# A change to a kernel

A Trainium2 kernel in Tile. Each change is traced through the code before it is run; then its result is given, and at the end why.

## The inputs

From the reference program:

~~~python
D_MODEL = 1024
BATCH = 1
SEQ = 256
DEPTH = 2
CHUNK = 64
MEM_LEN = 256
Q_BLOCK = 128
N_MIXERS = 2
DA_HEADS = 6
DA_HEAD_DIM = 64
DA_WIDTH = DA_HEADS * 2 * DA_HEAD_DIM
HG_HEADS = 6
HG_KEY_DIM = 128
HG_VAL_DIM = 128
HG_KEY_WIDTH = HG_HEADS * HG_KEY_DIM
HG_VAL_WIDTH = HG_HEADS * HG_VAL_DIM
MEM_HEADS = 4
MEM_HEAD_DIM = 64
MEM_WIDTH = MEM_HEADS * MEM_HEAD_DIM
MIX_WIDTH = DA_WIDTH + MEM_WIDTH
D_FF_DENSE = 2816
N_EXPERTS = 8
TOP_K = 2
D_FF_EXPERT = 3584
EPS = 1e-6
MASK_VALUE = -1e30
N_A = (DEPTH + 1) // 2
N_B = DEPTH // 2
kernel_name = "hybrid_diffattn_hgrn2_moe_trunk"
F32 = jnp.float32
_drawn_inputs = setup_inputs
def setup_inputs(seed: int = 0) -> dict:
    key = jax.random.key(seed)
    ks = iter(jax.random.split(key, 40))
    D = D_MODEL
    res = (2.0 * DEPTH) ** -0.5
    def nrm(shape, scale):
        return jax.random.normal(next(ks), shape, F32) * scale
    def gain(shape):
        return 1.0 + 0.02 * jax.random.normal(next(ks), shape, F32)
    return {
        "x": nrm((BATCH, SEQ, D), 1.0),
        "mem": nrm((BATCH, MEM_LEN, D), 1.0),
        "a_norm_mix": gain((N_A, D)),
        "a_w_in": nrm((N_A, D, 3 * DA_WIDTH + MEM_WIDTH), D ** -0.5),
        "a_lam_q1": nrm((N_A, DA_HEAD_DIM), 0.1),
        "a_lam_k1": nrm((N_A, DA_HEAD_DIM), 0.1),
        "a_lam_q2": nrm((N_A, DA_HEAD_DIM), 0.1),
        "a_lam_k2": nrm((N_A, DA_HEAD_DIM), 0.1),
        "a_subln": gain((N_A, 2 * DA_HEAD_DIM)),
        "a_mem_norm": gain((N_A, D)),
        "a_w_mem_kv": nrm((N_A, D, 2 * MEM_WIDTH), D ** -0.5),
        "a_w_out": nrm((N_A, MIX_WIDTH, D), MIX_WIDTH ** -0.5 * res),
        "b_norm_mix": gain((N_B, D)),
        "b_w_in": nrm((N_B, D, 2 * HG_KEY_WIDTH + 2 * HG_VAL_WIDTH + MEM_WIDTH), D ** -0.5),
        "b_lb_logits": nrm((N_B, HG_KEY_WIDTH), 0.5),
        "b_out_norm": gain((N_B, HG_VAL_DIM)),
        "b_mem_norm": gain((N_B, D)),
        "b_w_mem_kv": nrm((N_B, D, 2 * MEM_WIDTH), D ** -0.5),
        "b_w_out": nrm((N_B, HG_VAL_WIDTH + MEM_WIDTH, D), (HG_VAL_WIDTH + MEM_WIDTH) ** -0.5 * res),
        "dense_norm": gain((N_A, D)),
        "dense_w_gate_up": nrm((N_A, D, 2 * D_FF_DENSE), D ** -0.5),
        "dense_w_down": nrm((N_A, D_FF_DENSE, D), D_FF_DENSE ** -0.5 * res),
        "moe_norm": gain((N_B, D)),
        "moe_router": nrm((N_B, D, N_EXPERTS), D ** -0.5),
        "moe_w_gate_up": nrm((N_B, N_EXPERTS, D, 2 * D_FF_EXPERT), D ** -0.5),
        "moe_w_down": nrm((N_B, N_EXPERTS, D_FF_EXPERT, D), D_FF_EXPERT ** -0.5 * res),
        "final_norm": gain((D,)),
    }
def setup_inputs(seed=0):
    import zlib
    import numpy as np
    out = dict(_drawn_inputs(seed))
    spreads = {}
    factors = {'a_lam_k1': 3.43,
     'a_lam_q2': 3.707,
     'a_subln': 7.065,
     'a_mem_norm': 8.0,
     'b_norm_mix': 4.832,
     'b_out_norm': 24.296,
     'b_mem_norm': 27.337,
     'dense_norm': 4.795,
     'moe_norm': 11.164,
     'final_norm': 7.884}
    for name, (base, spread) in spreads.items():
        noise = np.random.default_rng([zlib.crc32(name.encode()), seed]).standard_normal(out[name].shape)
        drawn = base * np.exp(spread * noise) if base else spread * noise
        out[name] = __import__('jax').numpy.asarray(drawn.astype(out[name].dtype))
    for name, factor in factors.items():
        out[name] = (out[name] * factor).astype(out[name].dtype)
    return out
~~~

## The kernel

This version passes the check below. Parts that the changes do not touch are left out, as marked.

~~~python
import math
from contextlib import ExitStack
import numpy as np
import concourse.bass as bass
import concourse.tile as tile
from concourse import mybir
from concourse._compat import with_exitstack
F32 = mybir.dt.float32
F32R = mybir.dt.float32r
I32 = mybir.dt.int32
AF = mybir.ActivationFunctionType
ALU = mybir.AluOpType
AX = mybir.AxisListType
P = 128
D = 1024
S = 256
M = 256
KB = D // P
NH = 6
DW = 768
MH = 4
MD = 64
FFD = 2816
NE = 8
FFE = 3584
NJ = FFE // 512
CAP = 128
EPS = 1e-6
LAM0 = 0.8 - 0.6 * float(np.exp(-0.3 * 0))
SLOPES = [float(np.float32(2.0 ** (-8.0 * (i + 1) / NH))) for i in range(NH)]
BIG = 1e32
TINY = 2.0 ** -63
TW = 2048
C_ID, C_UP, C_ONE, C_IOTA, C_END = 0, 128, 256, 384, 512
T_DIST, T_END = 0, 384
R_SUB, R_ON, R_LAM, R_END = 0, 128, 256, 512
G_A, G_AM, G_D, G_B, G_BM, G_COLS = range(6)
RAW, RAW2, HL = 3, 8, 3
SB = 4
NT = 10 + 4 + 4 + 33 + 13 + 4
def _consts():
    c = np.zeros((P, C_END), np.float32)
    i = np.arange(P)
    c[:, C_ID:C_ID + P] = np.eye(P)
    c[:, C_UP:C_UP + P] = i[:, None] < i[None, :]
    c[:, C_ONE:C_ONE + P] = 1.0
    c[:, C_IOTA:C_IOTA + P] = i[None, :]
    t = np.zeros((P, T_END), np.float32)
    k = np.arange(S)
    for off, q0, nk in ((0, 0, 128), (128, 128, 256)):
        q = q0 + i
        d = np.abs(q[:, None] - k[None, :nk]).astype(np.float32)
        t[:, off:off + nk] = np.where(k[None, :nk] // 64 <= q[:, None] // 64, d, BIG)
    u = np.zeros((P, 9, P), np.float32)
    msk = np.zeros((P, 7, 64), np.int32)
    for l in range(8):
        b = 1 << l
        for tl in range(1 + (l == 7)):
            for col in range(P):
                g = tl * P + col
                mid = g // (2 * b) * (2 * b) + b
                tau = tl * P + i
                if g >= mid:
                    u[:, l + tl, col] = (tau >= mid) & (tau <= g)
                else:
                    u[:, l + tl, col] = (tau > g) & (tau < mid)
        if l < 7:
            n = np.arange(64)
            msk[:, l] = (i[:, None] // (2 * b) == n[None, :] // b) & (i[:, None] % (2 * b) < b)
    return c, t, u.reshape(P, 9 * P), msk.reshape(P, 7 * 64)
def _kb(w, c0, n=256):
    return w[:, c0:c0 + n].reshape(KB, P, n).transpose(1, 0, 2)
def _stream(i):
    out = []
    def add(a):
        out.append(np.ascontiguousarray(a).reshape(P, TW))
    aw, bw = i["a_w_in"][0], i["b_w_in"][0]
    kv = [i["a_w_mem_kv"][0], i["b_w_mem_kv"][0]]
# ... lines 79 to 87 stand in the diff
    for t in range(4):
        add(_kb(i["a_w_out"][0], 256 * t))
    gu, dn = i["dense_w_gate_up"][0], i["dense_w_down"][0]
    for f in range(FFD // 256):
        add(_kb(gu, 256 * f))
        add(_kb(gu, FFD + 256 * f))
        if f > 0:
            add(dn[256 * (f - 1):256 * f].reshape(2, P, D).transpose(1, 0, 2))
    add(dn[FFD - 256:].reshape(2, P, D).transpose(1, 0, 2))
    for c0 in (768, 1024, 1280, 2304, 2560, 2816, 3072, 0, 256, 512, 1536, 1792, 2048):
        add(_kb(bw, c0))
    for t in range(4):
        add(_kb(i["b_w_out"][0], 256 * t))
    gu, dn = i["moe_w_gate_up"][0], i["moe_w_down"][0]
    units = [(e, j) for e in range(NE) for j in range(NJ)]
    def down(e, j):
        for h in range(2):
            add(dn[e, 512 * j:512 * j + 512, 512 * h:512 * h + 512].reshape(4, P, 512).transpose(1, 0, 2))
    for e, j in units:
        for base in (0, FFE):
            for h in range(2):
                add(gu[e, 512 * h:512 * h + 512, base + 512 * j:base + 512 * j + 512].reshape(4, P, 512).transpose(1, 0, 2))
        down(e, j)
    return np.stack(out)
class Weights:
    def __init__(self, nc, wts, pool, order, side=None):
        self.nc, self.wts, self.order, self.side = nc, wts, order, side
        self.pool, self.more = pool, None
        self.loads = self.splits = self.used = self.turn = 0
        self.raw, self.ready, self.late = [], [], []
        self.limit = self.fine = len(order)
    def load(self, parts=1):
        if self.loads >= len(self.order):
            return
        if self.more is None or self.turn % (RAW + RAW2) < RAW:
            raw = self.pool.tile([P, TW], F32, tag="raw", bufs=RAW, name="raw")
        else:
            raw = self.more.tile([P, TW], F32, tag="raw2", bufs=RAW2, name="raw2")
        self.turn += 1
        w = TW // parts
        self.raw.append(raw)
        src = self.wts[self.order[self.loads]]
        self.loads += 1
        return [lambda c=c: self.nc.sync.dma_start(raw[:, c:c + w], src[:, c:c + w]) for c in range(0, TW, w)]
    def cut(self, n):
        return 1 if n < self.fine else 2 if n < len(self.order) - 1 else 4
    def issue(self):
        for dma in self.load(self.cut(self.loads)) or ():
            dma()
    def pieces(self, parts):
        while self.loads <= self.splits:
            self.issue()
        raw = self.raw.pop(0)
        hi = self.pool.tile([P, TW], F32R, tag="hi", bufs=HL, name="hi")
        lo = self.pool.tile([P, TW], F32R, tag="lo", bufs=HL, name="lo")
        self.splits += 1
        self.ready.append((hi, lo))
        w = TW // parts
        def first(c):
            self.nc.scalar.activation(hi[:, c:c + w], raw[:, c:c + w], AF.Copy)
        def rest(c):
            self.nc.vector.tensor_tensor(out=lo[:, c:c + w], in0=raw[:, c:c + w], in1=hi[:, c:c + w].bitcast(F32), op=ALU.subtract)
# ... lines 150 to 152 left out
    def split(self, parts=1):
        if self.splits >= len(self.order):
            return
        for first, rest in self.pieces(parts):
            first()
            if self.side is not None and parts == 1:
                self.late.append(rest)
                self.side.after(3, self.catch_up)
            else:
                rest()
# ... lines 163 to 165 left out
    def next(self, held=0):
        while self.splits < min(self.used - held + HL, self.limit):
            self.split(self.cut(self.splits))
# ... lines 169 to 174 left out
        self.todo, self.n, self.at, self.base = [], 0, 0, 0
    def phase(self):
        self.base = self.at
    def add(self, pos, fn, *args):
        self.after(self.base + pos - self.at, fn, *args)
# ... lines 180 to 193 left out
def trunk(ctx, tc, xT_in, memT_in, wts, gcols, grows, rows, lbl, router, cst_in, tab_in, u_in, msk_in, out):
    nc = tc.nc
    V, A, T, G = nc.vector, nc.scalar, nc.tensor, nc.gpsimd
# ... lines 197 to 199 left out
    wp = ctx.enter_context(pool("wp", "left"))
# ... lines 201 to 205 left out
    def pb():
        return ps.tile([P, 512], F32, tag="b", bufs=2, name="pb")
    def pc():
        return ps.tile([P, 512], F32, tag="c", bufs=3, name="pc")
    side = Side()
    W = Weights(nc, wts, wp, list(range(NT + NE * NJ * 6)), side)
# ... lines 212 to 218 left out
    W.order[NT:] = moe_order
    def mm3(o, sh, sl, mh, ml, first, last):
        T.matmul(o, lhsT=sh, rhs=mh, start=first, stop=False)
        T.matmul(o, lhsT=sh, rhs=ml, start=False, stop=False)
        T.matmul(o, lhsT=sl, rhs=mh, start=False, stop=last)
    def split(hi, lo, src):
        A.activation(hi, src, AF.Copy)
        V.tensor_tensor(out=lo, in0=src, in1=hi.bitcast(F32), op=ALU.subtract)
    def v2(o):
        return o.rearrange("p (a b) -> p a b", a=2)
    def rstd_of(ss, n, width):
        m = main.tile([P, 4], F32, name="meansq", bufs=4)
        r = main.tile([P, 4], F32, name="rstd", bufs=8)
        V.tensor_scalar(m[:, :width], ss, 1.0 / n, EPS, op0=ALU.mult, op1=ALU.add)
        G.tensor_tensor(out=r[:, :width], in0=m[:, :width], in1=nhalf[:, :width], op=ALU.pow)
        return r
    def scaled_blocks(hi, lo, xT, gi, ks):
        for k in ks:
            gk = gc[:, gi * KB + k:gi * KB + k + 1]
            A.activation(hi[:, k], xT[:, k], AF.Copy, scale=gk)
            V.scalar_tensor_tensor(lo[:, k], xT[:, k], gk, hi[:, k].bitcast(F32), op0=ALU.mult, op1=ALU.subtract)
    class Norm:
        def __init__(self):
            self.sq = {}
        def square(self, xT, ks):
            n = ks[0] // 2
            self.sq[n] = t1.tile([P, 2, S], F32, name="sq", bufs=3)
            A.activation(self.sq[n], xT[:, ks[0]:ks[0] + 2], AF.Square)
        def sum(self, ks):
            n = ks[0] // 2
            if n:
                V.tensor_tensor(out=self.sq[n], in0=self.sq[n], in1=self.sq[n - 1], op=ALU.add)
        def reduce(self):
            self.o = pc()
            for h in range(2):
                for i in range(2):
                    T.matmul(self.o[:, i:i + 1], lhsT=self.sq[KB // 2 - 1][:, h, i * P:(i + 1) * P], rhs=one,
                             start=h == 0 and i == 0, stop=h == 1 and i == 1)
        def rsqrt(self):
            self.r = rstd_of(self.o[:, 0:2], D, 2)
        def diag(self):
            self.dg = t1.tile([P, 2, P], F32, name="dg")
            for i in range(2):
                V.tensor_scalar(self.dg[:, i], ident, self.r[:, i:i + 1], None, op0=ALU.mult)
        def spread(self):
            o = pc()
            T.matmul(o[:, :S], lhsT=cst[:, C_ONE:C_ONE + P], rhs=self.dg.rearrange("p a b -> p (a b)"), start=True, stop=True)
            self.row = t1.tile([P, S], F32, name="row", bufs=2)
            A.activation(self.row, o[:, :S], AF.Copy)
        def blocks(self, at, xT, ks):
            side.after(at, self.square, xT, ks)
            side.after(at + 2, self.sum, ks)
        def plan(self, at, diag=5, spread=7):
            for d, fn in ((0, self.reduce), (2, self.rsqrt), (diag, self.diag), (spread, self.spread)):
                side.after(at + d, fn)
    def hilo():
        return (main.tile([P, KB, S], F32R, tag="hh", name="hh"), main.tile([P, KB, S], F32R, tag="hl", name="hl"))
    ALLK = tuple(range(KB))
    def group(o, act, w, tok, b, ks, first, last):
        hh, hl = act
        wh, wl = w
        for n, k in enumerate(ks):
# ... lines 281 to 288 left out
    def taken(held=0):
        return tuple(t.rearrange("p (k n) -> p k n", k=KB) for t in W.next(held))
    def product(act, tok):
        w = taken()
        o = v2(pa())
        for b in range(2):
            group(o, act, w, tok, b, ALLK, True, True)
        return o
    def products_staged(act, tok, stages, n):
        ws = [taken(m) for m in range(n)]
        os = [v2(pa()) for _ in range(n)]
        for m, ks in enumerate(stages):
# ... lines 301 to 304 left out
    def times_row(dst, o, row):
        V.tensor_tensor(out=dst, in0=o, in1=row.unsqueeze(1).to_broadcast([P, 2, S]), op=ALU.mult)
    def times_col(dst, o, r):
        for i in range(2):
            A.activation(dst[:, i], o[:, i], AF.Copy, scale=r[:, i:i + 1])
    def transposed(hi, lo, m, k2):
        o = pc()
        for k in range(2):
            for i in range(2):
                c = (2 * k2 + k) * P
                T.transpose(out=o[:, k * S + i * P:k * S + i * P + P], in_=m[:, i, c:c + P], identity=ident)
        split(hi[:, 2 * k2:2 * k2 + 2].rearrange("p a b -> p (a b)"),
              lo[:, 2 * k2:2 * k2 + 2].rearrange("p a b -> p (a b)"), o)
    class Softmax:
# ... lines 319 to 326 left out
        def exps(self):
            self.r = self.pl.tile([P, 4], F32, name="sm", bufs=4)
            n = 0
            for src in self.srcs:
                for m in range(src.shape[1]):
                    A.activation(self.s[:, n], src[:, m], AF.Exp, bias=self.mx[:, n:n + 1], scale=self.scale,
                                 accum_out=self.r[:, n:n + 1])
# ... lines 334 to 336 left out
    class MemAttention(Softmax):
        def __init__(self, pl, nb, banks, i, mixed):
            self.pl, self.nb, self.banks, self.i, self.mixed, self.pT, self.om = pl, nb, banks, i, mixed, {}, {}
        def scores(self, qm, km):
            i = self.i
            self.o = [self.banks(), self.banks()]
            for h2 in range(2):
                for hh in range(2):
                    rs = slice(hh * MD, hh * MD + MD)
                    T.matmul(self.o[hh][:, h2 * M:(h2 + 1) * M], lhsT=qm[rs, h2, i * P:(i + 1) * P], rhs=km[rs, h2],
                             start=True, stop=True)
        def maximum(self):
            s = self.pl.tile([P, MH, M], F32, tag="s", bufs=self.nb, name="sm_s")
            self.maxima(self.pl, s, [v2(self.o[0]), v2(self.o[1])], MD ** -0.5)
        def turn(self, hh):
            pt = pc()
            for h2 in range(2):
                for m in range(2):
                    n = h2 * 2 + m
                    T.transpose(out=pt[:, n * P:(n + 1) * P], in_=self.s[:, hh * 2 + h2, m * P:(m + 1) * P], identity=ident)
            self.pT[hh] = self.pl.tile([P, 4, P], F32, name="pT", bufs=2)
            A.activation(self.pT[hh].rearrange("p a b -> p (a b)"), pt, AF.Copy)
        def values(self, hh, vm):
            om = pc()
            for h2 in range(2):
                h = h2 * 2 + hh
                for m in range(2):
                    T.matmul(om[:, h2 * MD:(h2 + 1) * MD], lhsT=self.pT[hh][:, h2 * 2 + m], rhs=vm[:, m, h * MD:(h + 1) * MD],
                             start=m == 0, stop=m == 1)
            self.om[hh] = om
        def scaled(self, hh):
            V.tensor_tensor(out=self.mixed[:, self.i, DW:].rearrange("p (h2 hh d) -> p h2 hh d", h2=2, hh=2)[:, :, hh],
                            in0=self.om[hh][:, :P].rearrange("p (h d) -> p h d", h=2),
                            in1=self.r[:, 2 * hh:2 * hh + 2].unsqueeze(2).to_broadcast([P, 2, MD]), op=ALU.mult)
        def plan(self, at, qm, km, vm):
            side.add(at, self.scores, qm, km)
            side.add(at + 2, self.maximum)
            side.add(at + 5, self.exps)
            side.add(at + 9, self.invert)
            for hh in range(2):
                side.add(at + 9 + 2 * hh, self.turn, hh)
                side.add(at + 12 + 2 * hh, self.values, hh, vm)
                side.add(at + 13 + 2 * hh, self.scaled, hh)
    t1s = ExitStack()
    t1 = t1s.enter_context(pool("t1", "right"))
    gc = keep.tile([P, G_COLS * KB], F32, name="gc")
    xT = main.tile([P, KB, S], F32, tag="xT", name="xT")
    cst = keep.tile([P, C_END], F32, name="cst")
    rw = t1.tile([P, R_END], F32, name="rw")
    ident = cst[:, C_ID:C_ID + P]
    nhalf = keep.tile([P, 4], F32, name="nhalf")
    V.memset(nhalf, -0.5)
    ready = keep.tile([P, 1], F32, name="ready")
    A.activation(ready, nhalf[:, 0:1], AF.Exp)
    one = keep.tile([P, 1], F32, name="one")
    V.memset(one, 1.0)
    memT = keep.tile([P, KB, S], F32, tag="x", name="memT")
    nc.sync.dma_start(gc, gcols)
    with pool("ta", "right") as ta:
        tab = ta.tile([P, T_END], F32, name="tab")
        for h, dma in enumerate(W.load(4)):
            nc.sync.dma_start(xT[:, 2 * h:2 * h + 2], xT_in[:, 2 * h:2 * h + 2])
            dma()
        for n in range(2):
            for dma in W.load(4):
                dma()
        nc.sync.dma_start(cst, cst_in)
        act = hilo()
        for q, (first, rest) in enumerate(W.pieces(4)):
# ... lines 406 to 424 stand in the diff
        qT = ta.tile([P, 6, S], F32, name="qT")
        kT = ta.tile([P, 6, S], F32, name="kT")
        vt = ta.tile([P, 2, DW], F32, name="vt")
        qm = ta.tile([P, 2, S], F32, name="qm")
        mixed = t1.tile([P, 2, D], F32, tag="mixed", name="mixed")
        def scalars():
            ljunk = ta.tile([P, 64], F32, name="ljunk")
            for n in range(2):
                a = rw[:, R_LAM + n * 128:R_LAM + n * 128 + 64]
                b = rw[:, R_LAM + n * 128 + 64:R_LAM + n * 128 + 128]
                V.scalar_tensor_tensor(ljunk, a, 1.0, b, op0=ALU.mult, op1=ALU.mult, accum_out=lam[:, n:n + 1])
            A.activation(lam[:, 0:2], lam[:, 0:2], AF.Exp)
            V.scalar_tensor_tensor(lam[:, 2:3], lam[:, 1:2], -LAM0, lam[:, 0:1], op0=ALU.add, op1=ALU.subtract)
            V.tensor_scalar(sub, rw[:, R_SUB:R_SUB + P], 1.0 - LAM0, None, op0=ALU.mult)
        def lower():
            V.tensor_tensor(out=lb[:, 0], in0=lg, in1=lg, op=ALU.subtract)
            A.activation(lb[:, 0], lb[:, 0], AF.Exp)
            V.reciprocal(out=lb[:, 1], in_=lb[:, 0])
            V.tensor_tensor(out=lb[:, 0], in0=lb[:, 0], in1=lb[:, 1], op=ALU.mult)
            V.tensor_tensor(out=lb[:, 1], in0=lb[:, 0], in1=lb[:, 0], op=ALU.subtract)
            V.tensor_scalar(lb[:, 2], lb[:, 1], -1.0, 1.0, op0=ALU.mult, op1=ALU.add)
        class DiffAttention(Softmax):
            def __init__(self, t, i):
                self.t, self.i, self.nk = t, i, P * (i + 1)
            def scores(self):
                t, i, nk = self.t, self.i, self.nk
                self.o = [pb(), pb()]
                for h in range(2):
                    c = slice(h * nk, h * nk + nk)
                    for m in range(2):
                        rs = slice(m * 64, m * 64 + 64)
                        T.matmul(self.o[m][:, c], lhsT=qT[rs, 2 * t + h, i * P:(i + 1) * P], rhs=kT[rs, 2 * t + h, :nk],
                                 start=True, stop=True)
            def biased(self):
                t, i, nk = self.t, self.i, self.nk
                tb = tab[:, 0:128] if i == 0 else tab[:, 128:384]
                s = ta.tile([P, 4, S], F32, tag="s", bufs=SB, name="s")[:, :, :nk]
                for h in range(2):
                    for m in range(2):
                        V.scalar_tensor_tensor(s[:, 2 * h + m], tb, -8.0 * SLOPES[2 * t + h],
                                               self.o[m][:, h * nk:h * nk + nk], op0=ALU.mult, op1=ALU.add)
                self.maxima(ta, s, [s], 0.125)
            def combine(self):
                s, r = self.s, self.r
                self.invert()
                rl = ta.tile([P, 4], F32, name="rl", bufs=2)
                V.tensor_scalar(rl, r, lam[:, 2:3], None, op0=ALU.mult)
                for h in range(2):
                    V.tensor_scalar(s[:, 2 * h + 1], s[:, 2 * h + 1], rl[:, 2 * h + 1:2 * h + 2], None, op0=ALU.mult)
                    V.scalar_tensor_tensor(s[:, 2 * h], s[:, 2 * h], r[:, 2 * h:2 * h + 1], s[:, 2 * h + 1],
                                           op0=ALU.mult, op1=ALU.add)
            def turn(self):
                i, nk = self.i, self.nk
                pt = pc()
                for h in range(2):
                    for k in range(i + 1):
                        n = h * (i + 1) + k
                        T.transpose(out=pt[:, n * P:(n + 1) * P], in_=self.s[:, 2 * h, k * P:(k + 1) * P], identity=ident)
                self.aT = ta.tile([P, 2 * i + 2, P], F32, name=f"aT{i}", bufs=3)
# ... lines 484 to 505 stand in the diff
                for pos, fn in ((p, self.scores), (p + 2, self.biased), (p + 5 + 2 * i, self.exps),
                                (p + 9 + 3 * i, self.combine), (p + 12 + 4 * i, self.turn), (v, self.values),
                                (v + 3, self.rms), (v + 6, self.norm)):
                    side.add(pos, fn)
        ma = [None, None]
        kmv = [[kp.tile([P, 2, M], F32, name=f"{c}{n}") for c in ("km", "vm")] for n, kp in ((0, ta), (1, t1))]
        def mem_scaled(n, ks):
            if ma[n] is None:
# ... lines 514 to 531 stand in the diff
            times_row((qT, kT)[n % 2][:, n // 2 * 2:n // 2 * 2 + 2], os[n] if n < 3 else product(act, False), nx.row)
# ... lines 533 to 544 stand in the diff
    with pool("td", "right") as td:
        nd = Norm()
        act = (td.tile([P, KB, S], F32R, name="dh"), td.tile([P, KB, S], F32R, name="dl"))
        def residual(t, o):
            ks = (2 * t, 2 * t + 1)
            V.tensor_tensor(out=xT[:, ks[0]:ks[0] + 2], in0=o, in1=xT[:, ks[0]:ks[0] + 2], op=ALU.add)
            scaled_blocks(*act, xT, G_D, ks)
            nd.blocks(1, xT, ks)
        os = products_staged(oact, False, ((0, 1, 2, 3), (6, 7), (4, 5)), 1)
        for t in range(4):
            residual(t, os[t] if t < 1 else product(oact, False))
        side.phase()
        nd.plan(7, 4, 8)
        def ff(first=False):
            sg = td.tile([P, 2, S], F32, name="sg", bufs=2)
            if first:
                og, ou = products_staged(act, False, ((0, 1, 2, 3, 4, 5), (6, 7)), 2)
                times_row(sg, og, nd.row)
                A.activation(sg, sg, AF.Silu)
            else:
                times_row(sg, product(act, False), nd.row)
                side.after(2, A.activation, sg, sg, AF.Silu)
                ou = product(act, False)
            up = td.tile([P, 2, S], F32, name="up", bufs=2)
            times_row(up, ou, nd.row)
            V.tensor_tensor(out=up, in0=up, in1=sg, op=ALU.mult)
            ah = td.tile([P, 2, S], F32R, name="ah", bufs=2)
            al = td.tile([P, 2, S], F32R, name="al", bufs=2)
            split(ah, al, up)
            return ah, al
        def ff_down(n, a):
            wh, wl = (t.rearrange("p (f n) -> p f n", f=2) for t in W.next())
            last = n == FFD // 256 - 1
            for c in range(KB):
                for f in range(2):
                    mm3(acc[c // 2][:, c % 2 * S:(c % 2 + 1) * S], wh[:, f, c * P:(c + 1) * P], wl[:, f, c * P:(c + 1) * P],
                        a[0][:, f], a[1][:, f], n == 0 and f == 0 and c % 2 == 0, last and f == 1 and c % 2 == 1)
                side.tick()
                if last and c % 2:
                    settle(c // 2)
        act_b = hilo()
        nb = Norm()
        def settle(c):
            ks = (2 * c, 2 * c + 1)
            sl = xT[:, 2 * c:2 * c + 2]
            V.tensor_tensor(out=sl, in0=v2(acc[c]), in1=sl, op=ALU.add)
            scaled_blocks(*act_b, xT, G_B, ks)
            nb.blocks(8 - c, xT, ks)
        prev = ff(True)
        acc = [pb(), pb(), pc(), pc()]
        for n in range(1, FFD // 256):
            cur = ff()
            ff_down(n - 1, prev)
            prev = cur
        ff_down(FFD // 256 - 1, prev)
        act = act_b
        side.phase()
        nb.plan(14, 4, 8)
    with pool("th", "right") as th:
        uc = th.tile([P, 9, P], F32R, name="uc")
        G.dma_start(uc, u_in.rearrange("p (l t) -> p l t", l=9))
        msk = th.tile([P, 7, 64], I32, name="msk")
# ... lines 607 to 610 left out
        qm = th.tile([P, 2, S], F32, name="qm")
# ... lines 612 to 615 left out
        def forget(t, o):
            fz = th.tile([P, 2, S], F32, name="fz")
            times_row(fz, o, nb.row)
            sl = slice(2 * t, 2 * t + 2)
            def gates():
                A.activation(sig[:, sl], fz, AF.Sigmoid)
                A.activation(kT[:, sl], fz, AF.Sigmoid, scale=-1.0)
# ... lines 623 to 628 left out
        def output_gate(t, o):
            for i in range(2):
                A.activation(gs[:, i, 2 * t:2 * t + 2].rearrange("p h t -> p (h t)"), o[:, i], AF.Sigmoid,
# ... lines 632 to 641 left out
        def logs():
            for h in range(NH):
                A.activation(sig[:, h], sig[:, h], AF.Ln, bias=lb[:, 1, h:h + 1], scale=lb[:, 2, h:h + 1])
        def turn_logs(h2):
            o = pc()
# ... lines 647 to 650 left out
            split(fh[:, :, 2 * h2:2 * h2 + 2], fl[:, :, 2 * h2:2 * h2 + 2], o.rearrange("p (i h t) -> p i h t", i=2, h=2))
        def turn_x(i, k4):
            o = pc()
            for k in range(4):
                T.transpose(out=o[:, k * P:(k + 1) * P], in_=xT[:, 4 * k4 + k, i * P:(i + 1) * P], identity=ident)
            A.activation(x[:, i, k4 * 512:(k4 + 1) * 512], o, AF.Copy)
        class Hgrn:
# ... lines 658 to 660 left out
            def decay(self, n):
                if n == 0:
                    self.e = [main.tile([P, 4, 2, 2, P], F32, tag="xT", name="e0")]
# ... lines 664 to 667 left out
                o = pb()
                for c0, c1, l0 in ((0, 4, 0),) if l4 == 0 else (((0, 4, 4),) if i == 0 else ((0, 3, 4), (3, 4, 8))):
                    rhs = uc[:, l0:l0 + c1 - c0].rearrange("p l t -> p (l t)")
                    ov = o[:, c0 * P:c1 * P]
                    T.matmul(ov, lhsT=fh[:, i, h], rhs=rhs, start=True, stop=False)
                    T.matmul(ov, lhsT=fl[:, i, h], rhs=rhs, start=False, stop=True)
                A.activation(self.e[l4][:, :, hh, i], o.rearrange("p (l t) -> p l t", l=4), AF.Exp)
            def qk(self):
                return (t[:, 2 * self.g:2 * self.g + 2].rearrange("p h t -> p (h t)") for t in (qT, kT))
            def diagonal(self):
                q2, k2 = self.qk()
                self.at = th.tile([P, 4, P], F32, name="att", bufs=2)
                o = pc()
                for n in range(4):
                    T.matmul(o[:, n * P:(n + 1) * P], lhsT=k2[:, n * P:(n + 1) * P], rhs=q2[:, n * P:(n + 1) * P],
# ... lines 683 to 685 left out
            def decayed(self, l):
                b = 1 << l
                q2, k2 = self.qk()
# ... lines 689 to 695 left out
                V.tensor_tensor(out=part(z, 0), in0=part(k2, 0), in1=part(el, 0), op=ALU.mult)
                self.z[l] = z, za
            def level(self, l):
                z, za = self.z[l]
                self.o[l] = o = pc()
# ... lines 701 to 708 left out
            def merge(self, l):
# ... lines 710 to 715 left out
                else:
                    self.a7 = th.tile([P, 2, P], F32, name="a7")
                    A.activation(self.a7, v2(o[:, :2 * P]), AF.Copy)
            def outer(self):
                o = self.ov = pc()
                for hh in range(2):
                    h = 2 * self.g + hh
                    vh = [vt[:, i, h * P:(h + 1) * P] for i in range(2)]
# ... lines 724 to 727 left out
                self.ss = th.tile([P, 4], F32, name="ss4", bufs=2)
                junk = t1.tile([P, P], F32, tag="dg", name="junk")
                for n in range(4):
                    A.activation(junk, o[:, n * P:(n + 1) * P], AF.Square, accum_out=self.ss[:, n:n + 1])
            def rms(self):
                self.r = rstd_of(self.ss, P, 4)
            def norm(self):
                for n in range(4):
                    i, h = n // 2, 2 * self.g + n % 2
                    V.scalar_tensor_tensor(mixed[:, i, h * P:(h + 1) * P], self.ov[:, n * P:(n + 1) * P], self.r[:, n:n + 1],
                                           gs[:, i, h], op0=ALU.mult, op1=ALU.mult)
            def plan(self, at, step, out_at):
                for n in range(8):
                    side.add(at + n, self.decay, n)
                side.add(at + 5, self.diagonal)
                for l in range(8):
                    p0 = at + 7 + int(step * l)
                    side.add(p0, self.decayed, l)
                    side.add(p0 + 2, self.level, l)
                    side.add(p0 + 3, self.merge, l)
                side.add(out_at, self.outer)
                side.add(out_at + 2, self.rms)
                side.add(out_at + 5, self.norm)
# ... lines 751 to 759 left out
        for g, (p0, v0) in enumerate(((62, 90), (75, 98), (88, 109))):
            hg[g].plan(p0, 1.4, v0)
        first, second = products_staged(act, False, ((0, 1, 2, 3), (4, 5), (6, 7)), 2)
        third = product(act, False)
# ... lines 764 to 767 left out
        mixed = t1.tile([P, 2, D], F32, tag="mixed", name="mixed")
        gs = th.tile([P, 2, NH, P], F32, name="gs")
        for t in range(3):
            output_gate(t, product(act, True))
        times_row(qm, product(act, False), nb.row)
        for i in range(2):
            MemAttention(th, 2, pa, i, mixed).plan(57 + 8 * i, qm, *kmv[1])
        for t in range(3):
            times_row(qT[:, 2 * t:2 * t + 2], product(act, False), nb.row)
        vt = th.tile([P, 2, DW], F32, tag="sg", name="vt")
        for t in range(3):
            times_col(vt[:, :, t * 256:(t + 1) * 256], product(act, True), nb.r)
        side.run(side.base + 107)
        oact = hilo()
        for k2 in (3, 0, 1):
            transposed(*oact, mixed, k2)
# ... lines 784 to 789 left out
        transposed(*oact, mixed, 2)
# ... lines 791 to 794 left out
    W.more = ctx.enter_context(pool("raw2", "right"))
    W.turn = RAW
    for _ in range(RAW2):
        W.issue()
    xgh = main.tile([P, 2, D], F32R, tag="xT", name="xgh")
    xgl = mo.tile([P, 2, D], F32R, name="xgl")
    ss = mo.tile([P, 2, 4], F32, name="ss8")
    o_lg = pb()
# ... lines 803 to 807 left out
    A.activation(count_by.rearrange("p a b -> p (a b)"), cst[:, C_UP:C_UP + 2 * P], AF.Copy)
# ... lines 809 to 812 left out
        V.tensor_tensor(out=xs, in0=o[:, ts_], in1=xs, op=ALU.add)
        xg = scaled[t, tb] = mo.tile([P, 2, 256], F32, tag="ahm", name="xg", bufs=3)
        V.tensor_tensor(out=xg[:, ts_], in0=xs, in1=grow[:, cs_].unsqueeze(1).to_broadcast([P, len(tb), 256]), op=ALU.mult)
    def route_turn(t, tb):
        o = pc()
# ... lines 818 to 823 left out
        A.activation(xgT[:, :, ts_], o.rearrange("p (k i n) -> p k i n", k=2, i=2)[:, :, ts_], AF.Copy)
        turned[t, tb] = xgT
    def route_split(t, tb):
        cs_ = slice(t * 256, (t + 1) * 256)
        ts_ = slice(tb[0], tb[-1] + 1)
        split(xgh[:, ts_, cs_], xgl[:, ts_, cs_], scaled[t, tb][:, ts_])
# ... lines 830 to 835 left out
    def squares(t):
        cs_ = slice(t * 256, (t + 1) * 256)
        junk = mo.tile([P, 512], F32, tag="sgm", bufs=2, name="junk")[:, :256]
        for i in range(2):
            A.activation(junk, x[:, i, cs_], AF.Square, accum_out=ss[:, i, t:t + 1])
    turned, scaled = {}, {}
    for t in range(4):
# ... lines 843 to 846 left out
        elif t < 3:
            o = product(oact, True)
# ... lines 849 to 864 left out
    W.split()
# ... lines 866 to 874 left out
    V.tensor_tensor(out=eq, in0=lj, in1=le, op=ALU.is_equal)
    V.tensor_tensor(out=gt, in0=lj, in1=le, op=ALU.is_gt)
    V.tensor_tensor(out=eq, in0=eq, in1=low.unsqueeze(1).to_broadcast([P, 2, NE, NE]), op=ALU.mult)
    V.tensor_tensor(out=gt, in0=gt, in1=eq, op=ALU.add)
    V.tensor_reduce(out=rank, in_=gt, axis=AX.X, op=ALU.add)
    V.tensor_scalar(sel_r, rank, 1.5, None, op0=ALU.is_lt)
    o = pc()
# ... lines 882 to 887 left out
    class Gather:
        def __init__(self, e, pos, cr):
            self.e, self.pos, self.cr = e, pos, cr
        def onehot(self):
# ... lines 892 to 894 left out
            self.x = main.tile([P, 2, KB, P], F32R, tag="hh" if self.e % 2 == 0 else "hl", name="xs")
            self.t = {}
        def rows(self, q):
            o = pc()
# ... lines 899 to 903 left out
            A.activation(self.t[q], o[:, :256], AF.Copy)
        def turn(self, q):
            o = pc()
            for k in range(2):
                T.transpose(out=o[:, k * P:(k + 1) * P], in_=self.t[q][:, k * P:(k + 1) * P], identity=ident)
            split(self.x[:, 0, 2 * q:2 * q + 2].rearrange("p a b -> p (a b)"),
# ... lines 910 to 915 left out
        def scales(self):
            o = pc()
# ... lines 918 to 923 left out
            A.activation(self.gT, v2(o[:, :2 * P]), AF.Copy)
            self.cs = mo.tile([P, 2], F32, name="cs", bufs=2)
            A.activation(self.cs, o[:, 2 * P:2 * P + 2], AF.Copy)
# ... lines 927 to 933 left out
    W.catch_up()
# ... lines 935 to 937 left out
    o2 = pc()
# ... lines 939 to 941 left out
    V.tensor_reduce(out=s2, in_=ss, axis=AX.X, op=ALU.add)
    rx = rstd_of(s2, D, 2)
    mx = mo.tile([P, 2], F32, name="mxm")
    V.tensor_reduce(out=mx, in_=lg, axis=AX.X, op=ALU.max)
    comb = mo.tile([P, 2, NE], F32, name="comb")
    den = mo.tile([P, 2], F32, name="den")
    V.tensor_tensor(out=comb, in0=lg, in1=mx.unsqueeze(2).to_broadcast([P, 2, NE]), op=ALU.subtract)
    for i in range(2):
        A.activation(comb[:, i], comb[:, i], AF.Exp, scale=rx[:, i:i + 1])
    V.tensor_tensor(out=comb, in0=comb, in1=sel, op=ALU.mult)
    V.tensor_reduce(out=den, in_=comb, axis=AX.X, op=ALU.add)
    V.reciprocal(out=den, in_=den)
    V.tensor_tensor(out=den, in0=den, in1=rx[:, 0:2], op=ALU.mult)
    V.tensor_tensor(out=cr[:, :, :, 0], in0=comb, in1=den.unsqueeze(2).to_broadcast([P, 2, NE]), op=ALU.mult)
    V.tensor_tensor(out=cr[:, :, :, 1], in0=sel, in1=rx[:, 0:2].unsqueeze(2).to_broadcast([P, 2, NE]), op=ALU.mult)
    most = mo.tile([P, 1], F32, name="most")
    mosti = mo.tile([P, 1], I32, name="mosti")
    V.tensor_reduce(out=most, in_=o2[:, :NE], axis=AX.X, op=ALU.max)
# ... lines 960 to 964 left out
    class Unit:
# ... lines 966 to 971 left out
        def silu(self):
            self.sg = mo.tile([P, 512], F32, name="sgm", bufs=2)
            A.activation(self.sg, self.og, AF.Silu, scale=self.ga.cs[:, 1:2])
# ... lines 975 to 980 left out
        def turn(self):
            o = pc()
# ... lines 983 to 985 left out
            split(*(t.rearrange("p a b -> p (a b)") for t in self.a), o)
        def down(self, c, w):
            if self.j == 0:
                self.y.append(pb())
# ... lines 990 to 993 left out
    class Scatter:
        def __init__(self, ga, y):
            self.ga, self.y, self.s = ga, y, {}
        def split(self, c):
            self.s[c] = mo.tile([P, 512], F32R, tag="ahm", bufs=3, name="yh"), mo.tile([P, 512], F32R, tag="alm", bufs=3, name="yl")
            split(*self.s[c], self.y[c])
        def add(self, c, i):
            yh, yl = self.s[c]
            o = pc()
            T.matmul(o, lhsT=self.ga.gT[:, i], rhs=yh, start=True, stop=False)
            T.matmul(o, lhsT=self.ga.gT[:, i], rhs=yl, start=False, stop=True)
            sl = x[:, i, c * 512:(c + 1) * 512]
            V.tensor_tensor(out=sl, in0=o, in1=sl, op=ALU.add)
        def split_half(self, n):
            self.s[2 + n] = yh, yl = tuple(mo.tile([P, 512], F32R, tag=t, bufs=3, name="y2")[:, :256] for t in ("ahm", "alm"))
            split(yh, yl, self.y[1][:, n * 256:n * 256 + 256])
        def add_half(self, n):
            yh, yl = self.s[2 + n]
            o = v2(pc())
# ... lines 1013 to 1018 left out
    def squares_of(c, w, n):
        junk = mo.tile([P, 512], F32, tag="sgm", bufs=2, name="junk")[:, :w]
        for i in range(2):
            if n < 2:
                A.activation(junk, x[:, i, c:c + w], AF.Square, accum_out=ssf[:, i, n:n + 1])
            else:
                V.scalar_tensor_tensor(junk, x[:, i, c:c + w], 1.0, x[:, i, c:c + w], op0=ALU.mult, op1=ALU.mult,
                                       accum_out=ssf[:, i, n:n + 1])
    def experts(W, pos, cr, ga):
        prev, scat = None, None
        for e in range(NE):
            y = []
            gn = Gather(e + 1, pos, cr) if e + 1 < NE else None
            for j in range(NJ):
                u = Unit(ga, j, y)
                last = e == NE - 1 and j == NJ - 1
                if last:
                    W.limit -= 3
                if gn is not None and j == 3:
                    gn.onehot()
                for h in range(2):
                    u.gate(h, W.next())
# ... lines 1041 to 1050 left out
                for h in range(2):
                    u.up(h, W.next())
# ... lines 1053 to 1057 left out
                if last:
                    W.limit += 1
                if prev is not None:
                    for c in range(2):
                        prev.down(c, W.next())
                        if last and c == 0:
                            u.turn()
                            W.limit += 2
                        if prev.j == NJ - 1:
                            if c == 0:
                                scat = Scatter(prev.ga, prev.y)
                            scat.split(c)
# ... lines 1070 to 1074 left out
        prev.down(0, W.next())
        scat = Scatter(prev.ga, prev.y)
        scat.split(0)
        prev.down(1, W.next())
# ... lines 1079 to 1086 left out
    W.side = None
    W.fine = len(W.order) - 8
    grow = mo.tile([P, D], F32, name="grow")
    nc.sync.dma_start(grow, bass.AP(tensor=grows.tensor, offset=grows.offset + D, ap=[[0, P], [1, D]]))
    experts(W, pos, cr, g0)
# ... lines 1092 to 1094 left out
        V.tensor_scalar(pos, pos, float(CAP), None, op0=ALU.subtract)
# ... lines 1096 to 1100 left out
    res = main.tile([P, 2, D], F32, tag="xT", name="res")
    s2 = mo.tile([P, 2], F32, name="s2")
    V.tensor_reduce(out=s2, in_=ssf, axis=AX.X, op=ALU.add)
# ... lines 1104 to 1109 left out
def kernel(**inputs):
# ... lines 1111 to 1115 left out
    arrays = {
        "xT": f(i["x"][0].T.reshape(KB, P, S).transpose(1, 0, 2)),
        "memT": f(i["mem"][0].T.reshape(KB, P, S).transpose(1, 0, 2)),
        "wts": _stream(i),
        "gcols": np.concatenate([i[n][0].reshape(KB, P).T for n in ("a_norm_mix", "a_mem_norm", "dense_norm", "b_norm_mix",
# ... lines 1121 to 1125 left out
        "router": f(i["moe_router"][0].reshape(KB, P, NE).transpose(1, 0, 2)),
# ... lines 1127 to 1136 left out
~~~

## The check

Each version is built for the chip and then run in the instruction-level simulator with its race detector on. The run must end, and the outputs must be finite and agree with the reference within bounds. A version can fail by a data race, a semaphore race, a deadlock, NaN or inf, wrong values, a read of memory that it has not written, or a refusal by the build. The simulator fills memory that was never written with NaN and refuses most reads of bytes that still belong to an earlier tile. Tile gives a tile its slot at its first write; tiles of one tag take their slots in the order in which the code first writes them, while other ready work may be reordered; a deadlock over slots is found when the kernel is built.

## Change 1, to the kernel above

~~~diff
--- before.py
+++ after.py
@@ -79,9 +79,11 @@
     for t in range(3):
         add(_kb(aw, 256 * t))
         add(_kb(aw, 768 + 256 * t))
+    add(_kb(aw, 1536))
+    add(_kb(aw, 2304))
     for t in range(2):
         add(_kb(kv[0], 256 * t))
-    for c0 in (2304, 1536, 1792, 2048):
+    for c0 in (1792, 2048):
         add(_kb(aw, c0))
     for t in range(2):
         add(_kb(kv[1], 256 * t))
@@ -406,19 +408,19 @@
             scaled_blocks(*act, xT, G_A, (2 * q, 2 * q + 1))
             first()
             rest()
+        W.split(4)
         nc.sync.dma_start(tab, tab_in)
         nc.sync.dma_start(rw, bass.AP(tensor=rows.tensor, offset=rows.offset, ap=[[0, P], [1, R_END]]))
+        nx, nm = Norm(), Norm()
+        for k in range(0, KB, 2):
+            nx.square(xT, (k, k + 1))
+            nx.sum((k, k + 1))
+        W.split(4)
         nc.sync.dma_start(memT, memT_in)
         lg = t1.tile([P, NH], F32, name="lg")
         nc.sync.dma_start(lg, lbl)
         wr = keep.tile([P, KB, NE], F32, name="wr")
         nc.sync.dma_start(wr, router)
-        W.split(4)
-        nx, nm = Norm(), Norm()
-        for k in range(0, KB, 2):
-            nx.square(xT, (k, k + 1))
-            nx.sum((k, k + 1))
-        W.split(4)
         lam = ta.tile([P, 4], F32, name="lam")
         lb = t1.tile([P, 3, NH], F32, name="lb")
         sub = ta.tile([P, P], F32, name="sub")
@@ -484,22 +486,24 @@
                 A.activation(self.aT, pt[:, :2 * nk].rearrange("p (a b) -> p a b", a=2 * i + 2), AF.Copy)
             def values(self):
                 t, i = self.t, self.i
-                self.o = pc()
+                o = pc()
                 for h in range(2):
                     c = (2 * t + h) * P
                     for k in range(i + 1):
-                        T.matmul(self.o[:, h * P:(h + 1) * P], lhsT=self.aT[:, h * (i + 1) + k], rhs=vt[:, k, c:c + P],
+                        T.matmul(o[:, h * P:(h + 1) * P], lhsT=self.aT[:, h * (i + 1) + k], rhs=vt[:, k, c:c + P],
                                  start=k == 0, stop=k == i)
+                self.ov = ta.tile([P, 2 * P], F32, name="ov", bufs=3)
+                A.activation(self.ov, o[:, :2 * P], AF.Copy)
                 self.ss = ta.tile([P, 2], F32, name="ss2", bufs=3)
                 junk = ta.tile([P, P], F32, name="junk")
                 for h in range(2):
-                    A.activation(junk, self.o[:, h * P:(h + 1) * P], AF.Square, accum_out=self.ss[:, h:h + 1])
+                    A.activation(junk, self.ov[:, h * P:(h + 1) * P], AF.Square, accum_out=self.ss[:, h:h + 1])
             def rms(self):
                 self.r2 = rstd_of(self.ss, P, 2)
             def norm(self):
                 t, i = self.t, self.i
                 for h in range(2):
-                    V.scalar_tensor_tensor(mixed[:, i, (2 * t + h) * P:(2 * t + h + 1) * P], self.o[:, h * P:(h + 1) * P],
+                    V.scalar_tensor_tensor(mixed[:, i, (2 * t + h) * P:(2 * t + h + 1) * P], self.ov[:, h * P:(h + 1) * P],
                                            self.r2[:, h:h + 1], sub, op0=ALU.mult, op1=ALU.mult)
             def plan(self, p, v):
                 i = self.i
@@ -514,18 +518,18 @@
                 ma[n] = ta.tile([P, KB, S], F32R, name="mh"), ta.tile([P, KB, S], F32R, name="ml")
             scaled_blocks(*ma[n], memT, (G_AM, G_BM)[n], ks)
         for k in range(0, KB, 2):
-            nm.blocks(24 + k, memT, (k, k + 1))
+            nm.blocks(38 + 3 * k // 2, memT, (k, k + 1))
         nx.plan(13, 5, 9)
-        nm.plan(36, 6, 14)
+        nm.plan(52, 5, 10)
         side.add(25, scalars)
         side.add(27, lower)
-        for u, p0 in enumerate((26, 34, 42, 50, 58, 66)):
-            DiffAttention(u // 2, u % 2).plan(p0, 82 + 8 * (u // 2) + 2 * (u % 2))
-        for n, p0 in ((0, 34), (1, 74)):
-            for k in range(0, KB, 2):
-                side.add(p0 + 2 * k, mem_scaled, n, (k, k + 1))
+        for u, v0 in enumerate((62, 64, 90, 92, 98, 100)):
+            DiffAttention(u // 2, u % 2).plan(26 + 10 * u, v0)
+        for k in range(0, KB, 2):
+            side.add(41 + 3 * k, mem_scaled, 0, (k, k + 1))
+            side.add(81 + 2 * k, mem_scaled, 1, (k, k + 1))
         for i in range(2):
-            MemAttention(ta, SB, pb, i, mixed).plan(77 + 7 * i, qm, *kmv[0])
+            MemAttention(ta, SB, pb, i, mixed).plan(83 + 7 * i, qm, *kmv[0])
         pairs = tuple((k, k + 1) for k in range(0, KB, 2))
         os = [products_staged(act, False, pairs, 1)[0] for _ in range(2)] + [product(act, False)]
         for n in range(6):
@@ -533,12 +537,15 @@
         def mem_kv(n):
             times_row(kmv[n][0], product(ma[n], False), nm.row)
             times_col(kmv[n][1], product(ma[n], True), nm.r)
+        def values(t):
+            times_col(vt[:, :, t * 256:(t + 1) * 256], product(act, True), nx.r)
+        values(0)
+        times_row(qm, product(act, False), nx.row)
         mem_kv(0)
-        times_row(qm, product(act, False), nx.row)
-        for t in range(3):
-            times_col(vt[:, :, t * 256:(t + 1) * 256], product(act, True), nx.r)
+        values(1)
+        values(2)
         oact = hilo()
-        for k2, p0 in ((0, 95), (1, 101), (3, 104), (2, 108)):
+        for k2, p0 in ((0, 97), (1, 102), (3, 107), (2, 109)):
             side.add(p0, transposed, *oact, mixed, k2)
         mem_kv(1)
         side.run()
~~~

### Trace

1. The diff, hunk by hunk.
 - `_stream`: tiles 1536 and 2304 move ahead of `kv[0]`, leaving 1792 and 2048 after it. DRAM tile order only.
 - Prologue: one `W.split(4)` moves before the `tab` and `rw` DMAs. The `nx` squares and the other split move before the `memT`, `lg` and `wr` DMAs. Tags `raw`, `hi`, `lo`, `sq`.
 - `DiffAttention.values`: the result bank becomes a local `o`, copied to a new tile `ov`, [P, 256] F32, `bufs=3`, in `ta`. The squares and `norm` read `ov`.
 - Plans: new positions for `nm`, the six `DiffAttention` units, `mem_scaled` and `MemAttention`.
 - Products: `values(0)`, `qm`, `mem_kv(0)`, `values(1)`, `values(2)`, `mem_kv(1)`, with new `transposed` positions.

2. Does each product receive its own weights? Stream: q0 k0 q1 k1 q2 k2, 1536, 2304, kv0 k, kv0 v, 1792, 2048, kv1 k, kv1 v. Consumption: six q/k products, `values(0)` (1536), `qm` (2304), `mem_kv(0)` (two), `values(1)` (1792), `values(2)` (2048), `mem_kv(1)` (two). All fourteen agree, and with four output tiles the phase is 18, which is `10+4+4` in `NT`.

3. Prologue. Three loads are issued before any split: `W.load(4)` once, then twice in the loop. `W.pieces(4)` takes raw 0, and the two `W.split(4)` calls take raw 1 and raw 2. `hi` and `lo` have `HL = 3` slots, so three splits fit. Because `parts == 1` is false, `rest()` runs inline. The lines at the end of `pieces` are left out. If they issue a refill, its slot is freed by a split that needs only raw data already queued, so `tab` behind it on the sync queue is delayed and not blocked for ever. `nx` is created before its squares; `xT` has been loaded. `sq` has three slots: the fourth square needs slot 0, whose last reader is `sum((2, 3))`, written earlier. `tab` is first read at 28, `rw` at 25, `lg` at 27 and `memT` at 38, all emitted after their DMAs.

4. How many ticks does a product give? The body of `group` is left out. The printed numbers fix it: the third phase has 13 products and then `side.run(side.base + 107)`, and the old plan read value tiles at 82, 90 and 98 after 10, 11 and 12 products. Eight ticks per product fits both. Ends are then: three staged products 24, k1 32, q2 40, k2 48, v0 56, qm 64, km0 72, vm0 80, v1 88, v2 96, km1 104, vm1 112.

5. Memory norm. `38 + 3 * k // 2` gives 38, 41, 44, 47, with sums at 40, 43, 46, 49. `nm.plan(52, 5, 10)` gives reduce 52, rsqrt 54, diag 57, spread 62. `nm.row` is first read after tick 72, and `nm.r`, outside `diag`, after 80. `sq` allocation number eight at 47 needs number five, last read at the 43 sum. It closes.

6. `mem_scaled`. For n=0: 41, 47, 53, 59; km0 starts after 64. For n=1: 81, 85, 89, 93; km1 starts after 96. Could the n=1 write at 81 hit `mh`/`ml` while `ma[0]` is still to be read? The last reader of `ma[0]` is the vm0 product, ticks 73 to 80. Position 81 falls in the v1 product, which reads `act`. The margin is one tick, on the right side. The new tile then waits only on matmuls already emitted.

7. Score units, p = 26, 36, 46, 56, 66, 76. Pair t=0 exists from 24, t=1 from 32, t=2 from 48; uses begin at 26, 46 and 66. Biased: 28, 38, 48, 58, 68, 78. Exps: 31, 43, 51, 63, 71, 83. Combine: 35, 48, 55, 68, 75, 88. Turn: 38, 52, 58, 72, 78, 92. Values: 62, 64, 90, 92, 98, 100, each no earlier than its own turn. `vt` columns for t=0 are written after 56, t=1 after 88, t=2 after 96. First reads at 62, 90, 98 find them.

8. Rings. `aT0` is written at 38, 58, 78 and `aT1` at 52, 72, 92: three each for three slots. `s` has `SB = 4`: units take six, memory attention takes 85 and 92. The seventh needs unit 2 (turn 58), the eighth unit 3 (turn 72). `sm` is allocated at the exps; the eighth, at 95, needs unit 3, last used at 68. `maxima` is left out, but a maximum lives from biased to exps, and these spans (28-31, 38-43, ..., 78-83, 85-88, 92-95) do not overlap.

9. `ov` ring. Writes 62, 64, 90, 92, 98, 100; last reads 68, 70, 96, 98, 104, 106. The fourth needs the first (68), the fifth the second (70), the sixth the third (96). No wait points at a later emission. `ss2` has writes at the same ticks and reads at 65, 67, 93, 95, 101, 103, also clear.
 Operands: `A.activation(self.ov, o[:, :2 * P], AF.Copy)` reads PSUM and writes SBUF F32, which the Trainium skill's PSUM page allows ScalarE. The whole 256 columns are written by the matmuls for h=0 and h=1. In `o`, h=1's `start` clears bits and not data, as that page says, and h=0's group is complete by then.

10. `rstd`, eight slots: `nx.r` at 15, `nm.r` at 54, six units at 65 to 103. The ninth, for `nd`, finds a slot free: even `nx.r` has its last reader, `values(2)`, emitted at 96. `row` has two: `nx.row` ends at `qm`, `nm.row` in `mem_kv(1)`, both before `nd.spread`.

11. Memory attention at 83 and 90. `qm` exists from 64, `km` from 72, `vm` from 80; values are at 95, 97, 102, 104. `pb` has two banks: the last unit takes them at 76 and releases them at biased 78; memory attention takes 83 to exps 88, then 90 to 95. `pc` has three banks: unit results are now released in their own step; `om` lives one tick (95-96, 97-98, 102-103, 104-105). At 97 and 102 one `transposed` bank joins it. Three suffice. `pT`: turns 92, 94, 99, 101 against values 95, 97, 102, 104 with two slots: clear.

12. `oact`. `act` is last read by `values(2)`, ending at 96; `transposed` first writes `hh`/`hl` at 97. Block 0 needs norms 68, 70. Block 1 needs 96, 98, used at 102. Block 3 needs `scaled` at 96, 98, 103, 105, used at 107. Block 2 needs 104, 106, used at 109. `side.run()` drains the rest.

13. Space, printed tiles in bytes per partition:
 - `wp`: 9 x 8192 = 73728.
 - `main`: 24576 + 384 = 24960.
 - `keep`: about 10784.
 - `t1`: 2048 + 128 + 6144 + 1024 + 2048 + 8192 + 4096 = 23680.
 - `ta`: 1536 + 18432 + 2048 + 16384 + 9216 + 4096 + 16384 + 4096 + 3072 (`ov`) + about 1728 of small tiles = 76992.

 Total about 210100. The SBUF page gives about 208 KiB, leaving about 2,700. Left-out tiles could eat into this; none printed does.

14. Weighing: weights order, value tiles, rings and banks all close. The riskiest access is the write of `ma[1]` at 81, closed by the vm0 product ending at 80; next is the 3 KiB of `ov` in a nearly full SBUF. No fault follows from the printed lines, so the forecast is a pass.

Verdict before the run: it passes the check (chance of passing: 86 in 100).

### Result

The version passed the check.

## Why change 1 passed

A near version deadlocked:

~~~text
DeadlockException: Deadlock detected!
Tile raw_975 (needed by I-976, InstDMACopy from kernel.py::133) is waiting for a slot of tag 'raw' (without tag= or offset=, a tile's tag is its name) of pool 'wp' (bufs=3); all of that tag's slots are held by raw_670, raw_780, raw_875.
Tile mh_955 (needed by I-957, InstActivation from kernel.py::240) is waiting for a slot of tag 'mh' (without tag= or offset=, a tile's tag is its name) of pool 'ta' (bufs=1); all of that tag's slots are held by mh_553.
If the tiles on a line above must be live at the same time, raise bufs= for their tag or give some of them another tag.
  line 1138, in kernel: with tile.TileContext(nc) as tc:
~~~

From that version to this one:

~~~diff
--- before.py
+++ after.py
@@ -487,14 +487,16 @@
             def values(self):
                 t, i = self.t, self.i
-                self.o = pc()
+                o = pc()
                 for h in range(2):
                     c = (2 * t + h) * P
                     for k in range(i + 1):
-                        T.matmul(self.o[:, h * P:(h + 1) * P], lhsT=self.aT[:, h * (i + 1) + k], rhs=vt[:, k, c:c + P],
+                        T.matmul(o[:, h * P:(h + 1) * P], lhsT=self.aT[:, h * (i + 1) + k], rhs=vt[:, k, c:c + P],
                                  start=k == 0, stop=k == i)
+                self.ov = ta.tile([P, 2 * P], F32, name="ov", bufs=3)
+                A.activation(self.ov, o[:, :2 * P], AF.Copy)
                 self.ss = ta.tile([P, 2], F32, name="ss2", bufs=3)
                 junk = ta.tile([P, P], F32, name="junk")
                 for h in range(2):
-                    A.activation(junk, self.o[:, h * P:(h + 1) * P], AF.Square, accum_out=self.ss[:, h:h + 1])
+                    A.activation(junk, self.ov[:, h * P:(h + 1) * P], AF.Square, accum_out=self.ss[:, h:h + 1])
             def rms(self):
                 self.r2 = rstd_of(self.ss, P, 2)
@@ -502,5 +504,5 @@
                 t, i = self.t, self.i
                 for h in range(2):
-                    V.scalar_tensor_tensor(mixed[:, i, (2 * t + h) * P:(2 * t + h + 1) * P], self.o[:, h * P:(h + 1) * P],
+                    V.scalar_tensor_tensor(mixed[:, i, (2 * t + h) * P:(2 * t + h + 1) * P], self.ov[:, h * P:(h + 1) * P],
                                            self.r2[:, h:h + 1], sub, op0=ALU.mult, op1=ALU.mult)
             def plan(self, p, v):
@@ -524,7 +526,7 @@
         for u, v0 in enumerate((62, 64, 90, 92, 98, 100)):
             DiffAttention(u // 2, u % 2).plan(26 + 10 * u, v0)
-        for n, p0 in ((0, 41), (1, 74)):
-            for k in range(0, KB, 2):
-                side.add(p0 + 3 * k, mem_scaled, n, (k, k + 1))
+        for k in range(0, KB, 2):
+            side.add(41 + 3 * k, mem_scaled, 0, (k, k + 1))
+            side.add(81 + 2 * k, mem_scaled, 1, (k, k + 1))
         for i in range(2):
             MemAttention(ta, SB, pb, i, mixed).plan(83 + 7 * i, qm, *kmv[0])
~~~

The place most easily broken is the second use of the `mh` and `ml` tiles. `ma[1]` takes the one slot of each tag that `ma[0]` holds, and `ma[0]` is read until the second product of `mem_kv(0)` ends. At eight ticks a product (the body of `group` is left out) that product covers 72 to 80. `side.add(81 + 2 * k, mem_scaled, 1, (k, k + 1))` makes the first new write after its last matmul has been emitted.

The near version used `((0, 41), (1, 74))` with `p0 + 3 * k`, so the first write came at 74, with about six ticks of matmuls on `ma[0]` still to be emitted. The message names it: `mh_955` waits for the slot held by `mh_553`, and the waiting instruction I-957 is the activation.

The rest of the cycle is likely. The ScalarE activation blocks. The `lo` subtraction behind it blocks VectorE, so `combine` at 75 and the transposes at 78 stop, and the remaining `ma[0]` matmuls stand behind them. Splits stop too, so the three `raw` slots stay held and `raw_975` waits.

The deciding rule comes from the message: when all of a tag's slots are held, a tile gets a slot only when a holder is released. That release may not depend on work behind the waiting write.

On a chip. No chip run of this version is shown, and a pass in the simulator leaves that open.

The trace in hindsight. Step 6 decided it: it asked whether the write at 81 could meet `ma[0]` still unread, and closed it with the last reader ending at 80. The near version's deadlock with a first write at 74 supports that boundary. The near version also lacked the `ov` copy, but its message names `mh` and no `pc` bank, so the move from 74 to 81 is the difference that answers the message.

One wording in step 4 is false: it calls the first three products staged, but only two come from `products_staged`, and the third is a plain `product(act, False)`. The count of 24 ticks for the three does not change. The recounted positions, rings and a total of about 210100 bytes hold.

Step 4 infers eight ticks from printed positions, since the body of `group` is left out. Steps 5 to 7 and 10 to 12 rest on it. Step 3 guesses about a refill at the end of `pieces`. Step 8 infers the life of a maximum from the left-out `maxima`. Step 13 cannot count left-out tiles.

The pass settles, for the build and the simulator, the doubts about space and the refill.

To carry over. When a schedule change moves the first write of a tile whose tag has one slot, compute the tick of the last emitted read of the previous holder, and check that the new write comes after it, not in the middle of that product, or else that this read does not depend on work behind the waiting write.
